# A change to a kernel

A Trainium2 kernel in raw Bass. Each change is traced through the code before it is run; then its result is given, and at the end why.

## The inputs

From the reference program:

~~~python
D_MODEL = 1024
BATCH = 1
SEQ = 256
DEPTH = 2
RMS_EPS = 1e-6
MASK_VALUE = -1e30
LB_FLOOR = 1e-20
ATT_DK = 64
ATT_HEADS = D_MODEL // (2 * ATT_DK)
ATT_DV = 2 * ATT_DK
ATT_QK_WIDTH = ATT_HEADS * 2 * ATT_DK
ATT_V_WIDTH = ATT_HEADS * ATT_DV
ATT_BLOCK = 128
POOL_WINDOWS = (2, 4, 8, 16)
POOL_GROUPS = 4
POOL_WIDTH = D_MODEL
POOL_GW = POOL_WIDTH // POOL_GROUPS
HGRN_DK = 128
HGRN_DV = 128
HGRN_HEADS = D_MODEL // HGRN_DV
HGRN_K_WIDTH = HGRN_HEADS * HGRN_DK
HGRN_V_WIDTH = HGRN_HEADS * HGRN_DV
HGRN_CHUNK = 64
N_BRANCHES = 3
IN_SIZES = (ATT_QK_WIDTH, ATT_QK_WIDTH, ATT_V_WIDTH, POOL_WIDTH,
            HGRN_K_WIDTH, HGRN_K_WIDTH, HGRN_V_WIDTH, HGRN_V_WIDTH, N_BRANCHES * D_MODEL)
IN_COLS = sum(IN_SIZES)
PEER_HEADS = 8
PEER_DQ = 256
PEER_DHALF = PEER_DQ // 2
PEER_NKEYS = 128
PEER_NEXPERTS = PEER_NKEYS * PEER_NKEYS
PEER_TOPK = 16
PEER_TOKEN_BLOCK = 128
kernel_name = "hybrid_diffattn_pool_hgrn2_peer_adaln"
_drawn_inputs = setup_inputs
def setup_inputs(seed: int = 0) -> dict:
    key = jax.random.key(seed)
    ks = jax.random.split(key, 19)
    D = D_MODEL
    def nrm(k, shape, scale):
        return jax.random.normal(k, shape, jnp.float32) * scale
    return {
        "x": nrm(ks[0], (BATCH, SEQ, D), 1.0),
        "c": nrm(ks[1], (BATCH, D), 1.0),
        "ada_w": nrm(ks[2], (DEPTH, D, 6 * D), 0.5 * D ** -0.5),
        "ada_b": nrm(ks[3], (DEPTH, 6 * D), 0.02),
        "norm_mix_g": 1.0 + nrm(ks[4], (DEPTH, D), 0.05),
        "w_in": nrm(ks[5], (DEPTH, D, IN_COLS), D ** -0.5),
        "diff_lambda": nrm(ks[6], (DEPTH, 4, ATT_DK), 0.1),
        "diff_subln_g": 1.0 + nrm(ks[7], (DEPTH, ATT_DV), 0.05),
        "pool_w": nrm(ks[8], (DEPTH, POOL_GROUPS, POOL_GW, POOL_GW), POOL_GW ** -0.5),
        "pool_scale": 1.0 + nrm(ks[9], (DEPTH, POOL_WIDTH), 0.05),
        "hgrn_lower_bounds": 1.0 + nrm(ks[10], (DEPTH, HGRN_K_WIDTH), 0.1),
        "hgrn_norm_g": 1.0 + nrm(ks[11], (DEPTH, HGRN_DV), 0.05),
        "w_out": nrm(ks[12], (DEPTH, D, D), D ** -0.5),
        "norm_ffn_g": 1.0 + nrm(ks[13], (DEPTH, D), 0.05),
        "peer_w_query": nrm(ks[14], (DEPTH, D, PEER_HEADS * PEER_DQ), D ** -0.5),
        "peer_sub_keys": nrm(ks[15], (DEPTH, 2, PEER_NKEYS, PEER_DHALF), PEER_DHALF ** -0.5),
        "peer_u": nrm(ks[16], (DEPTH, PEER_NEXPERTS, D), D ** -0.5),
        "peer_v": nrm(ks[17], (DEPTH, PEER_NEXPERTS, D), 1.0),
        "final_g": 1.0 + nrm(ks[18], (D,), 0.05),
    }
def setup_inputs(seed=0):
    import zlib
    import numpy as np
    out = dict(_drawn_inputs(seed))
    spreads = {}
    factors = {'hgrn_lower_bounds': 26.098}
    for name, (base, spread) in spreads.items():
        noise = np.random.default_rng([zlib.crc32(name.encode()), seed]).standard_normal(out[name].shape)
        drawn = base * np.exp(spread * noise) if base else spread * noise
        out[name] = __import__('jax').numpy.asarray(drawn.astype(out[name].dtype))
    for name, factor in factors.items():
        out[name] = (out[name] * factor).astype(out[name].dtype)
    return out
~~~

## The kernel

This version passes the check below. Parts that the changes do not touch are left out, as marked.

~~~python
import math
from contextlib import ExitStack
import concourse.bass as bass
from concourse import mybir
F32 = mybir.dt.float32
U32 = mybir.dt.uint32
U8 = mybir.dt.uint8
I32 = mybir.dt.int32
ALU = mybir.AluOpType
ACT = mybir.ActivationFunctionType
AX = mybir.AxisListType.X
P = 128
D = 1024
T = 256
NT = T // P
DEPTH = 2
KC = D // P
HEADS = 8
PAIRS = HEADS // 2
SECT = 11
AQ, AK, HQ, HF, PP, AV, HI, HG, ZA, ZP, ZR = range(SECT)
# ... lines 22 to 37 left out
HGROUPS = NT * GROUPS
LGROUPS = HEADS * HGROUPS
# ... lines 40 to 45 stand in the diff
G2_BLOCKS = 4
BIG = 2.0 ** 32
LN_BIG = 32 * math.log(2.0)
B_Z = (0, 1, 2)
B_S0, B_S1, B_LA, B_LB, B_O = 3, 4, 5, 6, 7
B_Q, B_SC = 0, 1
B_ACC = 4
# ... lines 53 to 59 stand in the diff
B_HQ = ((0, 2), (0, B_LB))
NTP = 17
NHTA = 15
# ... lines 63 to 69 stand in the diff
LAST_TILE = [max(i for i in range(2 * HEADS) if TILES[i][1] == t) for t in range(NT)]
LEAD = (LAST_TILE[0] + 1) * GROUPS + 4
# ... lines 72 to 79 left out
class Chain:
    def __init__(self, eng, sem):
        self.eng, self.sem, self.base, self.n = eng, sem, 0, 0
    def __call__(self, ins):
        ins.then_inc(self.sem, 1)
# ... lines 85 to 87 left out
def build(nc, x, c, ada_rows, ada_bcol, gain_col, w_in, diff_lambda, diff_subln_g, pool_w, pool_scale,
          bounds_col, hgrn_norm_g, w_out, peer_w_query, peer_sub_keys,
          peer_uv, final_g, out):
    with ExitStack() as ctx:
        def sb(name, shape, dt=F32):
            return ctx.enter_context(nc.sbuf_tensor(name, shape, dt))
        def sem(name):
            return ctx.enter_context(nc.semaphore(name))
        PS = ctx.enter_context(nc.psum_tensor("PS", [P, 8, 512], F32))
        def bank(b):
            return PS[:, b, :]
        xs = sb("xs", [P, NT, D])
        tok = sb("tok", [P, NT, D])
        hT = sb("hT", [P, KC, T])
        ada = sb("ada", [P, 4, D])
        braw = sb("braw", [P, 2, D])
        crow = sb("crow", [P, D])
        gain = crow[:]
        adac = sb("adac", [P, DEPTH, NFIRST])
        ccol = sb("ccol", [P, 2, 3, 2])
# ... lines 108 to 114 stand in the diff
        wbuf = [wall[:, j * WSZ:(j + 1) * WSZ] for j in range(2)]
        wz = [w.rearrange("p (k s n) -> p k s n", k=KC, s=SECT) for w in wbuf]
        wo_sb = wbuf[0][:, 0:KC * D].rearrange("p (k n) -> p k n", k=KC)
        pair_rows = [[wall[:, (SLOT0[b] + s) * 2 * D:(SLOT0[b] + s + 1) * 2 * D] for s in range(GROUP)]
# ... lines 119 to 127 left out
        early_rows = [ada[:, 1], ada[:, 2], ada[:, 3], braw[:, 0], braw[:, 1]]
        first = ([wbuf[1][:, i * 2 * D:(i + 1) * 2 * D].rearrange("p (b d) -> p b d", b=2) for i in range(5)]
# ... lines 130 to 151 left out
        def part(*shape):
            n = math.prod(shape)
            mix_at[0] += n
            a = mix[:, mix_at[0] - n:mix_at[0]]
            if len(shape) == 1:
                return a
            names = "abc"[:len(shape)]
            return a.rearrange(f"p ({' '.join(names)}) -> p {' '.join(names)}", **dict(zip(names, shape)))
        ssc = part(2, 384)
# ... lines 161 to 166 stand in the diff
        vrev = part(P)
        psc = part(2, P)
        subg = part(P)
        ng = part(P)
        mix_at[0] = 2 * KC * CH
        pwt = part(2, T)
        ga = part(2, P)
        gr = part(2, P)
        spair = part(2, 2, P)
        osb = part(4, P)
        iscr = mreg(1, 0, 400).bitcast(I32)
        fm = mreg(1, 400, LEVELS * P).rearrange("p (l n) -> p l n", l=LEVELS)
        wq = ([braw[:].rearrange("p b d -> p (b d)"), ring[0]]
              + [mix[:, i * KC * CH:(i + 1) * KC * CH] for i in range(NAHEAD)]
              + [tail] + [wall[:, b * 2 * D:(b + 1) * 2 * D] for b in QUERY_SLOTS])
        wqv = [w.rearrange("p (k n) -> p k n", k=KC) for w in wq]
        turn = sb("turn", [P, 2, P])
        ident, flip = turn[:, 0], turn[:, 1]
# ... lines 185 to 223 left out
        s_crow, s_firstd, s_col, s_a1 = sem("s_crow"), sem("s_firstd"), sem("s_col"), sem("s_a1")
# ... lines 225 to 237 left out
        s_cstv = sem("s_cstv")
        s_vc = sem("s_vc")
# ... lines 240 to 246 stand in the diff
        s_lamd, s_lame = sem("s_lamd"), sem("s_lame")
        s_smused = sem("s_smused")
# ... lines 249 to 260 left out
        s_A, s_atp, s_at, s_avp = sem("s_A"), sem("s_atp"), sem("s_at"), sem("s_avp")
# ... lines 262 to 277 left out
        s_half, s_part, s_parts, s_square = sem("s_half"), sem("s_part"), sem("s_parts"), sem("s_square")
        s_early_ms, s_early_rs, s_early = sem("s_early_ms"), sem("s_early_rs"), sem("s_early")
# ... lines 280 to 285 stand in the diff
            slots = range(lo // (2 * D), -(-(lo + SECT * P) // (2 * D)))
            return max([LAST_GROUP[b] for b in range(NBUF) for s in range(GROUP) if SLOT0[b] + s in slots],
                       default=LGROUPS - NBUF)
        def brow(v, n):
            return v.rearrange("(o n) -> o n", o=1).to_broadcast([P, n])
        def block_of(m, p):
            return m * 2 if p == 2 else m * 4 + (NFIRST + p * 2)
        def early_block(l, i):
            return (l, 2 * (HEADS * 3 - G2_BLOCKS + i)) if i < G2_BLOCKS else (l + 1, 2 * (HEADS - EARLY_BLOCKS[l] + i))
# ... lines 295 to 298 left out
        def _(sp):
            sp.dma_start(crow[:], brow(c[0], D)).then_inc(s_c, 16)
            def load_small(l):
                sp.dma_start(lamr[:], brow(diff_lambda[l].rearrange("a n -> (a n)"), 256)).then_inc(s_small, 16)
                sp.dma_start(subg[:], brow(diff_subln_g[l], P)).then_inc(s_small, 16)
                sp.dma_start(ng[:], brow(hgrn_norm_g[l], P)).then_inc(s_small, 16)
            def load_gain(v):
                sp.dma_start(gain, brow(v, D)).then_inc(s_gain, 16)
            def load_wq(l, h, done):
                sp.dma_start(wq[h], peer_w_query[l, h]).then_inc(done, 16)
            for i in range(NFIRST // 2):
                if i == 1:
                    sp.dma_start(xs[:], x[0].rearrange("(t p) d -> p t d", p=P)).then_inc(s_x, 16)
                elif i == 2:
                    sp.dma_start(bcol[:], ada_bcol).then_inc(s_cols[0], 16)
                    sp.dma_start(gcol[:], gain_col).then_inc(s_cols[1], 16)
                    sp.dma_start(col[:], bounds_col).then_inc(s_par, 16)
                sp.dma_start(first[i], ada_v[0][:, 2 * i:2 * i + 2, :]).then_inc(s_first[i], 16)
            for l in range(DEPTH):
                def load_w(h, j, chunks=range(KC)):
                    for k in chunks:
                        sp.dma_start(wz[j][:, k].rearrange("p s n -> p (s n)"),
                                     w_in[l, bass.ds(h, 1), k].rearrange("o p m -> p (o m)")).then_inc(s_w[j], 16)
# ... lines 322 to 328 left out
                def load_pool(g):
                    sp.dma_start(pwt[:], pool_w[l, bass.ds(g, 1), :, :].rearrange("o (h p) d -> p (o h) d", p=P)
                                 ).then_inc(s_pw, 16)
                    sp.dma_start(psc[:].rearrange("p a n -> p (a n)"),
                                 pool_scale[l:l + 1, bass.ds(g * T, T)].to_broadcast([P, T])).then_inc(s_pw, 16)
                def load_first_blocks():
                    n = len(early_rows)
                    for i in range(2 * EARLY_BLOCKS[0]):
# ... lines 337 to 340 left out
                        layer, j = early_block(0, i // 2)
                        sp.dma_start(early_rows[i % n], ada_v[layer][:, j + i % 2, :]).then_inc(s_eb[i % n], 16)
                def load_early_blocks(blocks):
                    for i in blocks:
                        b = BLOCK0[l] + i
                        layer, j = early_block(l, i)
                        for s in range(2):
# ... lines 348 to 350 left out
                            sp.dma_start(braw[:, s], ada_v[layer][:, j + s, :]).then_inc(s_b[s], 16)
                def load_blocks(m, which):
                    for p in which:
                        b = m * BLOCKS[l] + (BLOCK0[l] + EARLY_BLOCKS[l] + p)
                        layer = l + 1 if p == 2 else l
# ... lines 356 to 395 left out
                sp.wait_ge(s_z, UNITS * (HEADS * l + 7))
# ... lines 397 to 402 stand in the diff
                sp.dma_start(keys_raw, peer_sub_keys[l].rearrange("a k d -> k a d")).then_inc(s_keys, 16)
# ... lines 404 to 410 left out
                if l + 1 == DEPTH:
# ... lines 412 to 416 left out
            rows = out[0].rearrange("(t p) d -> p t d", p=P)
            sp.wait_ge(s_early, 1)
            sp.dma_start(rows[:, 0, :], tok[:, 0, :]).then_inc(s_out[0], 16)
            for hf in range(2):
                half = slice(hf * 512, (hf + 1) * 512)
                sp.wait_ge(s_fin, hf + 1)
                sp.dma_start(rows[:, 1, half], tok[:, 1, half]).then_inc(s_out[1 + hf], 16)
# ... lines 424 to 426 left out
        def _(pool):
            pc = Chain(pool, s_pc)
            pc(nc.gpsimd.memset(ident[:], 0.0))
            pc.sync()
            nc.gpsimd.affine_select(out=ident[:], in_=ident[:], compare_op=ALU.not_equal, fill=1.0, base=0,
# ... lines 432 to 477 left out
            for l in range(DEPTH):
# ... lines 479 to 493 left out
                for g in range(LGROUPS):
# ... lines 495 to 497 left out
                    if g == LEAD + NBUF + 1 and l + 1 < DEPTH:
                        pool.wait_ge(s_lead_ms, l + 1)
                        root(1, D, 0).then_inc(s_lead_rs, 1)
                    elif g == LEAD + NBUF + 1:
                        pool.wait_ge(s_early_ms, 1)
                        root(1, D, 0).then_inc(s_early_rs, 1)
# ... lines 504 to 512 left out
                    for s in range(GROUP):
                        k = q * GROUP + s
                        nc.gpsimd.indirect_dma_start(
                            out=pair_rows[b][s], out_offset=None, in_=uv_rows,
                            in_offset=bass.IndirectOffsetOnAxis(ap=idx[i % 2][:, k:k + 1], axis=0)).then_inc(s_uv[b], 16)
# ... lines 518 to 524 left out
        def _(act):
# ... lines 526 to 531 left out
            def evac_hT(l, b):
                act.wait_ge(s_tp, NTP * l + 4 + b + 1)
                nc.scalar.activation(hT[:, 2 * b:2 * b + 2, :].rearrange("p k t -> p (k t)"), bank(b),
                                     ACT.Copy).then_inc(s_hTa, 1)
# ... lines 536 to 543 left out
            for l in range(DEPTH):
# ... lines 545 to 563 left out
                H0 = HEADS * l
                def unit_ready(n, u):
                    act.wait_ge(s_z, (n + H0) * UNITS + (u + 1))
                def evac(n, j, u, g=None):
                    b = bank(B_Z[u % 3])
                    unit_ready(n, u)
                    if u == 0:
                        nc.scalar.mul(qk[j][:, 0, :], b[:, 0:T], 0.125)
                        nc.scalar.activation(qk[j][:, 1, :], b[:, T:2 * T], ACT.Copy).then_inc(s_zev, 1)
# ... lines 573 to 576 left out
                    elif u == 2:
                        nc.scalar.activation(pb[:, j, 16:16 + T], b[:, 0:T], ACT.Copy).then_inc(s_zev, 1)
# ... lines 579 to 588 left out
                def step(n, m, jm, g):
                    jn = 1 - jm
                    def log_forget(m):
                        act.wait_ge(s_F, m + (H0 + 1))
                        nc.scalar.activation(XD[:, 3, :], XD[:, 0, :], ACT.Ln).then_inc(s_ln, 1)
                    def decays(m):
                        act.wait_ge(s_D, m + (H0 + 1))
                        xf = XD.rearrange("p l t -> p (l t)")
                        nc.scalar.activation(xf, xf, ACT.Exp).then_inc(s_E, 1)
                    if n is not None:
                        log_forget(m)
                        if not (isinstance(n, int) and n < 2 and l == 0):
                            act.wait_ge(s_mix, n + (mixed(l) - 1))
                        evac(n, jn, 0)
                    act.wait_ge(s_mx, m + (H0 + 1))
# ... lines 604 to 610 left out
                    act.wait_ge(s_vrp, m + (H0 + 1))
                    nc.scalar.activation(vrev, bank(B_S0)[:, 384:512], ACT.Copy).then_inc(s_vr, 1)
                    if n is None:
                        act.wait_ge(s_q0c, l + 1)
                        nc.scalar.activation(q0c[:], bank(B_O)[:, 0:2], ACT.Copy).then_inc(s_q0cev, 1)
                        nc.scalar.activation(e4[jm][:, :, 3, :], last_unit()[:, :, 1, :], ACT.Sigmoid).then_inc(s_zev, 1)
                    if n is not None:
# ... lines 618 to 620 left out
                            act.wait_ge(s_pooled, g + (PAIRS * l + 1))
                        evac(n, jn, 2)
                        evac(n, jn, 3)
                        evac(n, jn, 4)
                        if isinstance(n, int) and n == HEADS - 1:
                            log_forget(n)
                            decays(n)
                            for b in range(2):
                                evac_hT(l, b)
                            unit_ready(n, 5)
                            nc.scalar.activation(av[jn], last_unit()[:, :, 0, :], ACT.Copy)
# ... lines 632 to 643 left out
                def turn_evac(k, t, done):
                    act.wait_ge(s_tp, NTP * l + done)
                    src = bank(B_TURN[0 if k == KC - 2 else 1 + t])[:, t * P:(t + 1) * P]
                    nc.scalar.activation(hT[:, k, t * P:(t + 1) * P], src, ACT.Copy).then_inc(s_hTa, 1)
# ... lines 648 to 650 left out
                nc.scalar.activation(left_sq, xs[:, 0, 0:512], ACT.Square, scale=1.0 / math.sqrt(D),
                                     accum_out=ms[:, 0:1]).then_inc(s_left_ms, 1)
                act.wait_ge(s_kt, l + 1)
                nc.scalar.activation(keysT.rearrange("p a d -> p (a d)"), bank(B_KEYS)[:, 0:256],
                                     ACT.Copy).then_inc(s_kte, 1)
                def state_evac(t):
                    for i in range(2):
                        act.wait_ge(s_tp, NTP * l + 14 + 2 * t + i)
                        nc.scalar.activation(hT[:, 4 * i:4 * i + 4, t * P:(t + 1) * P],
                                             bank(B_H[t][i]).rearrange("p (k n) -> p k n", k=4), ACT.Copy
# ... lines 661 to 678 left out
                def q_evac(h):
                    act.wait_ge(s_chunk, h + (HEADS * l + 1))
                    nc.scalar.activation(qT[h % 2].rearrange("p a t -> p (a t)"), bank(B_Q), ACT.Copy).then_inc(s_qev, 1)
# ... lines 682 to 739 left out
        def _(pe):
            mm = nc.tensor.matmul
# ... lines 742 to 749 left out
            for l in range(DEPTH):
                H0 = HEADS * l
# ... lines 752 to 762 left out
                def project_halves():
                    pe.wait_ge(s_qev, HEADS * l)
                    pe.wait_ge(s_scfree, len(TILES) * l)
                    for t in range(NT):
                        for k in range(KC):
# ... lines 768 to 777 left out
                            for u in range(3):
                                for i, s in enumerate(((AQ, AK), (HQ, HF), (PP,))[u]):
                                    o = i * T + t * P
                                    ins = mm(bank(B_Z[u])[:, o:o + P], wz[0][:, k, s, :], hT[:, k, t * P:(t + 1) * P],
                                             start=(t == 0 and k == 0 and i == 0), stop=(k == KC - 1), skip_group_check=True)
                                if t == NT - 1 and k == KC - 1:
                                    ins.then_inc(s_z, 1)
                def project_first():
                    for k in range(KC):
# ... lines 787 to 791 left out
                        for u in range(3):
                            for i, s in enumerate(((AQ, AK), (HQ, HF), (PP,))[u]):
                                ins = mm(bank(B_Z[u])[:, i * T:(i + 1) * T], wz[0][:, k, s, :], hT[:, k, :],
                                         start=(k == 0 and i == 0), stop=(k == KC - 1), skip_group_check=True)
                            if k == KC - 1:
                                ins.then_inc(s_z, 1)
                def project(n, j, u):
                    b = bank(B_Z[u % 3])
                    if u == 0:
                        pe.wait_ge(s_w[j], n * 64 + 48 * H0 if j == 0 else (n - 1) * 64 + (64 * H0 + 128))
                    pe.wait_ge(s_zev, (n + H0) * UNITS + (u - 2))
                    if u < 3:
                        for i, s in enumerate(((AQ, AK), (HQ, HF), (PP,))[u]):
                            for k in range(KC):
                                ins = mm(b[:, i * T:(i + 1) * T], wz[j][:, k, s, :], hT[:, k, :],
                                         start=(k == 0), stop=(k == KC - 1))
                    elif u in (3, 4):
                        t = u - 3
                        for k in range(KC):
                            ins = mm(b, hT[:, k, t * P:(t + 1) * P], wz[j][:, k, HI:ZP + 1, :],
                                     start=(k == 0), stop=(k == KC - 1))
                    else:
                        for t in range(NT):
                            for k in range(KC):
                                ins = mm(b[:, t * 256:(t + 1) * 256], hT[:, k, t * P:(t + 1) * P],
                                         wz[j][:, k, AV:ZR + 1:ZR - AV, :], start=(k == 0), stop=(k == KC - 1))
                    ins.then_inc(s_z, 1)
                def turn_chunk(k, t):
                    return nc.tensor.transpose(bank(B_TURN[0 if k == KC - 2 else 1 + t])[:, t * P:(t + 1) * P], tok[:, t, k * P:(k + 1) * P], ident[:])
                def out_proj(t, hf, chunks):
                    for k in chunks:
                        i = mm(bank(B_WO[t][hf]), hT[:, k, t * P:(t + 1) * P], wo_sb[:, k, hf * 512:(hf + 1) * 512],
                               start=(k == 0), stop=(k == KC - 1))
                    return i
                def scores(m, jm):
                    pe.wait_ge(s_zev, (m + H0) * UNITS + 1)
                    for a, b in enumerate((B_S0, B_S1)):
                        r = slice(64 * a, 64 * a + 64)
                        mm(bank(b)[:, 0:256], qk[jm][r, 0, P:T], qk[jm][r, 1, :], start=True, stop=True)
                        i = mm(bank(b)[:, 256:384], qk[jm][r, 0, 0:P], qk[jm][r, 1, 0:P], start=True, stop=True)
                    i.then_inc(s_sc, 1)
                def turn_values(m, jm):
                    pe.wait_ge(s_ms, m + (NR * l + 1))
                    pe.wait_ge(s_zev, (m + H0) * UNITS + 5)
                    mm(bank(B_S0)[:, 384:512], flip[:], vg[jm][:, 1, 0, :], start=True, stop=True).then_inc(s_vrp, 1)
                def levels(m, jm):
                    pe.wait_ge(s_X, m + (H0 + 1))
                    for lv in range(LEVELS + 1):
                        if lv == CROSS:
                            i = mm(bank(B_LB)[:, 384:512], XD[:, lv, 0:P], XD[:, lv, P:T], start=True, stop=True)
                            continue
                        b, o = (B_LA, lv * P) if lv < 4 else (B_LB, (lv - 4) * P)
                        mm(bank(b)[:, o:o + P], XD[:, lv, 0:P], XD[:, lv, P:T], start=True, stop=True)
                    for ck in range(2):
                        i = mm(bank(B_O)[:, ck * P:(ck + 1) * P], kk[:, ck * P:(ck + 1) * P],
                               hq[jm][:, ck * P:(ck + 1) * P], start=True, stop=True)
                    i.then_inc(s_lv, 1)
                def turn_weights(m):
                    pe.wait_ge(s_A, m + (H0 + 1))
                    pe.wait_ge(s_vr, m + (H0 + 1))
# ... lines 852 to 862 stand in the diff
                    mm(bank(B_S1)[:, P:2 * P], AT[:, 0, :], av[jm][:, 0, :], start=True, stop=False)
                    mm(bank(B_S1)[:, P:2 * P], AT[:, 1, :], av[jm][:, 1, :], start=False, stop=True
                       ).then_inc(s_avp, 1)
                def recur(m, jm):
                    mm(bank(B_O)[:, 0:P], AH[:, 0, :], vg[jm][:, 0, 0, :], start=True, stop=True)
                    mm(bank(B_O)[:, P:2 * P], AH[:, 1, :], vrev, start=True, stop=False)
                    mm(bank(B_O)[:, P:2 * P], AH[:, 2, :], vg[jm][:, 0, 0, :], start=False, stop=True
                       ).then_inc(s_op, 1)
                def pool_out(g, tiles=range(NT), done=s_y):
                    pe.wait_ge(s_pooled, g + (PAIRS * l + 1))
                    pe.wait_ge(s_pw, g * 32 + (32 * PAIRS * l + 32))
                    for t in tiles:
                        for hf in range(2):
                            i = mm(bank(B_O if done is s_y_rest else B_LA)[:, t * T:(t + 1) * T], pooled[:, hf, t * P:(t + 1) * P],
                                   pwt[:, hf, :], start=(hf == 0), stop=(hf == 1))
# ... lines 878 to 884 stand in the diff
                    for u in (1, 2, 3):
                        project(n, jn, u)
# ... lines 887 to 898 stand in the diff
                    project(n, jn, 5)
                def last_step():
# ... lines 901 to 903 left out
                    pe.wait_ge(s_zev, UNITS * (H0 + HEADS) - 1)
# ... lines 905 to 908 left out
                    for a in range(2):
                        for k in range(KC):
                            i = mm(bank(B_O)[:, a:a + 1], wqv[0][:, k, a * P:(a + 1) * P], acol[:, KC + k:KC + k + 1],
# ... lines 912 to 919 left out
                    pe.wait_ge(s_zev, UNITS * (H0 + HEADS))
# ... lines 921 to 925 left out
                    pe.wait_ge(s_AH, m + (H0 + 1))
# ... lines 927 to 964 left out
                def half_queries(h, t):
                    dst = bank(B_HQ[h][t])[:, 0:2 * P]
# ... lines 967 to 1014 left out
                def key_scores(i):
# ... lines 1016 to 1021 left out
                    for a in range(2):
                        o = (i % 2 * 2 + a) * P
                        ins = mm(bank(B_SC)[:, o:o + P], qT[h % 2][:, a, t * P:(t + 1) * P], keysT[:, a, :],
                                 start=True, stop=True)
                    ins.then_inc(s_psc, 1)
                def expert_sum(g):
# ... lines 1028 to 1030 left out
                    for s in range(GROUP):
                        for hf in range(2):
                            ins = mm(bank(B_ACC + 2 * t + hf), diag[:, b, s, :],
                                   pair_rows[b][s][:, D + hf * 512:D + (hf + 1) * 512], start=(i == FIRST_TILE[t] and g % GROUPS == 0 and s == 0),
                                   stop=(i == LAST_TILE[t] and g % GROUPS == GROUPS - 1 and s == GROUP - 1),
                                   skip_group_check=True)
                    ins.then_inc(s_vacc, 1)
                def expert_rows(g):
                    b = g % NBUF
                    for s in range(GROUP):
                        last = s == GROUP - 1
                        pe.wait_ge(s_diag if last else s_row_diag, LGROUPS * l + g + 1 if last else l + 1)
                        for hf in range(2):
                            ins = mm(bank(B_ACC + 2 + hf), diag[:, b, s, :],
                                     pair_rows[b][s][:, D + hf * 512:D + (hf + 1) * 512], start=False, stop=last,
# ... lines 1046 to 1058 stand in the diff
                        expert_sum(g)
                    else:
# ... lines 1061 to 1067 stand in the diff
                        half_queries(g - 1, 1).then_inc(s_chunk, 1)
                    if q in (2, 3) and i % 2 == 1 and i // 2 + 2 < HEADS:
# ... lines 1070 to 1072 left out
                    if g == LEAD + 9 and l + 1 < DEPTH:
                        pe.wait_ge(s_lead_tok, l + 1)
                        for half in range(2):
                            for k in range(4 * half, 4 * half + 4):
                                ins = nc.tensor.transpose(bank(B_LEAD[half])[:, k % 4 * P:(k % 4 + 1) * P],
                                                          tok[:, 0, k * P:(k + 1) * P], ident[:])
                            ins.then_inc(s_tp, 1)
        @block.vector
        def _(dve):
            v = nc.vector
            ch = Chain(dve, s_vc)
            def copy(o, i):
                return v.tensor_copy(o, i)
# ... lines 1086 to 1105 left out
            def constants():
# ... lines 1107 to 1116 left out
                ch(v.tensor_tensor(lbp[:], lbp[:], small[:, 32:40].unsqueeze(1).to_broadcast([P, 2, 8]), ALU.mult))
# ... lines 1118 to 1131 left out
                ch(copy(lmask[:], fm))
                ch(copy(iota16[:], iscr[:, 384:400]))
                ch(copy(nd[:, 256:384], iscr[:, 128:256]))
                copy(nd[:, 0:256], iscr[:, 0:256]).then_inc(s_cstv, 1)
                ch.sync()
                for g in range(4):
                    ch(sts(rc16[:, g, :], iota16[:], 1.0, float(WINDOWS[g]), ALU.add, ALU.min))
                ch.sync()
# ... lines 1140 to 1149 stand in the diff
                dve.wait_ge(s_rs, k + 1)
                ch(scale_rows(0))
                scale_rows(1).then_inc(s_tok, 1)
            def normed(k, t):
                dve.wait_ge(s_rs, k + 1)
                for c in (slice(0, 512), slice(512, D)):
                    ch(stt(tok[:, t, c], xs[:, t, c], rs[:, t:t + 1], ada[:, 2, c], ALU.mult, ALU.mult))
                    ch.sync()
                    v.tensor_tensor(tok[:, t, c], tok[:, t, c], ada[:, 1, c], ALU.add).then_inc(s_tok, 1)
            def evac_hT(l):
                for b in (2, 3):
                    dve.wait_ge(s_tp, NTP * l + b + 1)
                    for k in (2 * b, 2 * b + 1):
                        i = sts(hT[:, k, :], bank(B_S0 + b)[:, (k % 2) * T:(k % 2 + 1) * T], adac[:, l, KC + k:KC + k + 1],
# ... lines 1164 to 1168 left out
            for i in range(NFIRST // 2):
                if i == 5:
                    dve.wait_ge(s_cols[0], 16)
                    for l in range(DEPTH):
# ... lines 1173 to 1177 left out
                for j in range(2):
                    w = first[i][:, j, :]
                    ins = dot(w, w, crow[:], adac[:, 0, 2 * i + j:2 * i + j + 1])
                    if j == 0:
                        ch(ins)
                ins.then_inc(s_firstd, 1)
# ... lines 1184 to 1186 left out
            for l in range(DEPTH):
                H0 = HEADS * l
                if l == 0:
                    fold_cols(adac[:, l, :], l, 0, NFIRST).then_inc(s_a1, 1)
# ... lines 1191 to 1209 left out
                sts(subg[:], subg[:], 1.0 - lambda_init(l), None, ALU.mult, ALU.bypass).then_inc(s_mix, 1)
                def lanes(a, at, *dims):
# ... lines 1212 to 1220 stand in the diff
                    for s in range(2):
                        if l == 0:
# ... lines 1223 to 1226 left out
                            row = braw[:, s]
                            dve.wait_ge(s_b[s], (b - EARLY_BLOCKS[0]) * 16 + 16)
# ... lines 1229 to 1235 stand in the diff
                    b = h * BLOCKS[l] + (BLOCK0[l] + EARLY_BLOCKS[l] + p)
                    j = block_of(h, p)
                    for i in range(2):
                        dve.wait_ge(s_b[i], (b - EARLY_BLOCKS[0]) * 16 + 16)
                        dot(braw[:, i], braw[:, i], crow[:], ccol[:, jm, p, i:i + 1]).then_inc(s_bused, 1)
                    dve.wait_ge(s_bused, b * 2 + 2)
# ... lines 1242 to 1248 stand in the diff
                    for c, cols in enumerate((slice(0, P), slice(T - 1, P - 1, -1))):
                        ch(sts(kk[:, c * P:(c + 1) * P], e3[j][:, 2, cols], oml[:, l, bass.ds(h, 1)], dlt[:, l, bass.ds(h, 1)],
# ... lines 1251 to 1256 left out
                def gates_ready(h, units):
                    dve.wait_ge(s_zev, h * UNITS + (H0 * UNITS + units))
                def pool_gate(j):
                    ch(v.tensor_tensor(spair[:, :, j, :], e4[j][:, :, 2, :],
                                       psc[:, j:j + 1, :].to_broadcast([P, 2, P]), ALU.mult))
                def attend_gate(j):
                    ch(v.tensor_tensor(ga[:], e4[j][:, :, 1, :], subg[:].unsqueeze(1).to_broadcast([P, 2, P]), ALU.mult))
                def recur_gate(j):
                    return v.tensor_tensor(gr[:], e4[j][:, :, 0, :], vg[j][:, :, 1, :], ALU.mult)
                def recur_gains(j):
# ... lines 1267 to 1269 left out
                    return v.tensor_tensor(gr[:], gr[:], ng[:].unsqueeze(1).to_broadcast([P, 2, P]), ALU.mult)
# ... lines 1271 to 1278 left out
                def pool_sums(h, g):
                    dve.wait_ge(s_zev, h * UNITS + (H0 * UNITS + 3))
                    src = pb[:]
                    for k in range(4):
                        d, lo = 1 << k, (2 << k) - 1
                        dst = pt[k % 2]
# ... lines 1285 to 1287 left out
                        src = dst
# ... lines 1289 to 1295 left out
                def biased(h):
                    dve.wait_ge(s_sc, h + (H0 + 1))
# ... lines 1298 to 1304 left out
                def exponents(h):
                    dve.wait_ge(s_ln, h + (H0 + 1))
# ... lines 1307 to 1326 left out
                def difference(h):
                    dve.wait_ge(s_exp, h + (H0 + 1))
# ... lines 1329 to 1337 left out
                def decayed(h, j):
                    dve.wait_ge(s_E, h + (H0 + 1))
# ... lines 1340 to 1346 left out
                def turned(h):
                    dve.wait_ge(s_atp, h + (H0 + 1))
                    copy(AT.rearrange("p b q -> p (b q)"), bank(B_S0)[:, 0:384]).then_inc(s_at, 1)
                def assemble(h):
                    dve.wait_ge(s_lv, h + (H0 + 1))
# ... lines 1352 to 1369 left out
                def attended(h):
                    dve.wait_ge(s_avp, h + (H0 + 1))
                    ch(copy(osb[:, 0:2, :].rearrange("p a n -> p (a n)"), bank(B_S1)[:, 0:T]))
                def recurred(h):
                    dve.wait_ge(s_op, h + (H0 + 1))
                    ch(copy(osb[:, 2:4, :].rearrange("p a n -> p (a n)"), bank(B_O)[:, 0:T]))
                def squares():
                    ch.sync()
                    for i in range(4):
                        ins = dot(am[:, 0:P], osb[:, i, :], osb[:, i, :], ms[:, i:i + 1])
# ... lines 1380 to 1382 left out
                    ins.then_inc(s_ms, 1)
                def merge(h, j, g):
# ... lines 1385 to 1392 left out
                    if j == 1:
# ... lines 1394 to 1398 left out
                        mp = tok[:, :, bass.ds(g * T, T)]
                        i = v.tensor_tensor(mp, mp, sp2, ALU.add)
                    i.then_inc(s_mix, 1)
                def last_merge(h, g, t):
# ... lines 1403 to 1405 left out
                    ch(v.tensor_tensor(own, bank((B_LA, B_O)[t])[:, t * T:(t + 1) * T], own, ALU.mult))
# ... lines 1407 to 1414 left out
                def step(h, j, g):
# ... lines 1416 to 1425 left out
                    assemble(h)
# ... lines 1427 to 1436 stand in the diff
                    biased(h)
# ... lines 1438 to 1443 left out
                    assemble(h)
# ... lines 1445 to 1450 stand in the diff
                    biased(h + 1)
# ... lines 1452 to 1474 left out
                with dve.Fori(0, PAIRS - 1) as g:
                    ch.base, ch.n = g * MIX_CHAIN[l] + start, 0
                    step(g * 2, 0, g)
                    step(g * 2 + 1, 1, g)
                assert ch.n == MIX_CHAIN[l], ch.n
                ch.base, ch.n = 0, start + (PAIRS - 1) * MIX_CHAIN[l]
                last_pair(HEADS - 2, PAIRS - 1)
                def add_mixed(t):
                    for hf in range(2):
                        dve.wait_ge(s_wod, 4 * l + 2 * t + hf + 1)
                        c0 = hf * 512
                        ch(v.tensor_tensor(tok[:, t, c0:c0 + 512], bank(B_WO[t][hf]), ada[:, 0, c0:c0 + 512], ALU.mult))
                    ch.sync()
                    ch(v.tensor_tensor(xs[:, t, :], xs[:, t, :], tok[:, t, :], ALU.add))
# ... lines 1489 to 1494 stand in the diff
                        ch(v.tensor_tensor(tok[:, 0, c], bank(B_WO[0][hf]), ada[:, 0, c], ALU.mult))
# ... lines 1496 to 1499 left out
                    v.tensor_tensor_reduce(out=tok[:, 0, 512:D], in0=xs[:, 0, 512:D], in1=xs[:, 0, 512:D], scale=1.0 / D, scalar=0.0,
# ... lines 1501 to 1503 left out
                    for hf in range(2):
                        c = slice(hf * 512, (hf + 1) * 512)
                        ch(v.tensor_tensor(tok[:, 0, c], xs[:, 0, c], ada[:, 2, c], ALU.mult))
                    ch.sync()
                    dve.wait_ge(s_rs, NR * l + HEADS + 2)
                    for hf in range(2):
                        c = slice(hf * 512, (hf + 1) * 512)
                        stt(tok[:, 0, c], tok[:, 0, c], rs[:, 0:1], ada[:, 1, c], ALU.mult, ALU.add).then_inc(s_tok, 1)
                update_first()
                last_merge(HEADS - 1, PAIRS - 1, 1)
                def top8(vals, ids, src):
                    apart(dve)
                    ch(v.max(out=vals, in_=src))
                    ch.sync()
                    apart(dve)
                    ch(v.max_index(ids, vals, src))
                def top16(vals, ids, src, scratch, freed=None):
                    top8(vals[:, 0:8], ids[:, 0:8], src)
                    i = v.match_replace(out=scratch, in_to_replace=vals[:, 0:8], in_values=src, imm_value=-3.4e38)
                    if freed is None:
# ... lines 1524 to 1647 left out
                def add_experts(t):
                    dve.wait_ge(s_vacc, summed(l) + (LAST_TILE[t] + 1) * GROUPS)
                    for hf in range(2):
                        c0 = hf * 512
                        ch(v.tensor_tensor(tok[:, t, c0:c0 + 512], bank(B_ACC + 2 * t + hf), ada[:, 3, c0:c0 + 512], ALU.mult))
# ... lines 1653 to 1661 left out
                for g in range(LGROUPS):
                    i, q = g // GROUPS, g % GROUPS
                    if g == LEAD:
# ... lines 1665 to 1667 left out
                        if l + 1 < DEPTH:
# ... lines 1669 to 1671 left out
                    if g == LEAD + 7 and l + 1 == DEPTH:
# ... lines 1673 to 1675 left out
                    if g == LEAD + 7 and l + 1 < DEPTH:
                        fold_cols(adac[:, l + 1, :], l + 1, 0, NFIRST).then_inc(s_a1, 1)
                        dve.wait_ge(s_lead_rs, l + 1)
                        scale_rows(0).then_inc(s_lead_tok, 1)
                    if g + 1 < LGROUPS:
# ... lines 1681 to 1689 stand in the diff
                            route_half(i + 1, 0)
                        elif q == 1:
# ... lines 1692 to 1699 left out
            v.tensor_tensor_reduce(out=tok[:, 1, 512:D], in0=xs[:, 1, 512:D], in1=xs[:, 1, 512:D], scale=1.0 / D, scalar=0.0,
                                   op0=ALU.mult, op1=ALU.add, accum_out=ms[:, 3:4]).then_inc(s_parts, 1)
            dve.wait_ge(s_rs, NR * DEPTH + 1)
# ... lines 1703 to 1708 left out
def kernel(**inputs):
# ... lines 1710 to 1714 left out
    def columns(a, n):
        return a.reshape(DEPTH, n, P).transpose(2, 0, 1)
    gains = np.ones((DEPTH, 6, D), np.float32)
# ... lines 1718 to 1735 left out
~~~

## The check

Each version is built for the chip and then run in the instruction-level simulator with its race detector on. The run must end, and the outputs must be finite and agree with the reference within bounds. A version can fail by a data race, a semaphore race, a deadlock, NaN or inf, wrong values, a read of memory that it has not written, or a refusal by the build. The simulator fills memory that was never written with NaN and refuses most reads of bytes that still belong to an earlier tile.

## Change 1, to the kernel above

~~~diff
--- before.py
+++ after.py
@@ -40,6 +40,7 @@
 CH = 256
 NADA = 6 * D // P
 NFIRST = 2 * D // P
+ROWS = 4 * KC
 BLOCKS = (3, 2)
 BLOCK0 = (0, 3 * HEADS)
 EARLY_BLOCKS = (6, 4)
@@ -53,7 +54,6 @@
 B_WO = ((0, 1), (2, B_LB))
 B_KEYS = B_S1
 B_H = ((B_S0, B_LA), (2, B_LB))
-B_G2 = (B_S0, B_O)
 B_TURN = (B_S0, B_LA, B_O)
 B_LEAD = (B_S0, B_S1)
 B_REST = (B_LA, B_LB)
@@ -63,7 +63,7 @@
 NTOK = 5
 UNITS = 6
 NAHEAD = 3
-MIX_CHAIN = (160, 158)
+MIX_CHAIN = (152, 150)
 def lambda_init(layer):
     return 0.8 - 0.6 * math.exp(-0.3 * layer)
 TILES = [(0, 0)] + [(i // 2, 0) if i % 2 == 0 else (i // 2 - 1, 1) for i in range(2, 2 * HEADS)] + [(HEADS - 1, 1)]
@@ -108,7 +108,7 @@
         ecol = sb("ecol", [P, max(EARLY_BLOCKS), 2])
         bcol = sb("bcol", [P, DEPTH, NADA])
         gcol = sb("gcol", [P, DEPTH, NADA])
-        acol = sb("acol", [P, 3 * KC])
+        acol = sb("acol", [P, ROWS])
         q0c = sb("q0c", [P, 2])
         WSZ = KC * SECT * P
         wall = sb("wall", [P, 2 * WSZ + KC * CH])
@@ -161,6 +161,7 @@
         kk = part(T)
         bs = part(T + P)
         lamr = part(256)
+        arow = part(P)
         mix_at[0] = KC * CH
         am = part(384)
         AH = part(3, P)
@@ -240,7 +241,7 @@
         s_pc = sem("s_pc")
         s_pcol = sem("s_pcol")
         s_pexp = sem("s_pexp")
-        s_g2 = sem("s_g2")
+        s_rowed, s_bounce, s_rows = sem("s_rowed"), sem("s_bounce"), sem("s_rows")
         s_six, s_seven, s_six_rest, s_y_rest = sem("s_six"), sem("s_seven"), sem("s_six_rest"), sem("s_y_rest")
         s_q1, s_q1ev = sem("s_q1"), sem("s_q1ev")
         s_chunk = sem("s_chunk")
@@ -280,6 +281,7 @@
         s_fin = sem("s_fin")
         ada_v = [ada_rows[l].rearrange("(b p) d -> p b d", p=P) for l in range(DEPTH)]
         uv_rows = peer_uv.rearrange("l e d -> (l e) d")
+        bounce = nc.dram_tensor("bounce", (DEPTH, ROWS, P), F32, kind="Internal").ap()
         LAST_GROUP = [max(range(b, LGROUPS, NBUF)) for b in range(NBUF)]
         def freed_by(j, k):
             lo = (j * KC + k) * SECT * P
@@ -397,6 +399,10 @@
                 sp.dma_start(wo_sb, w_out[l].rearrange("(k p) n -> p k n", p=P)).then_inc(s_wo, 16)
                 sp.wait_ge(s_bused, 2 * (BLOCK0[l] + HEADS * BLOCKS[l]))
                 load_wq(l, 0, s_r[1])
+                sp.wait_ge(s_rowed, l + 1)
+                sp.dma_start(bounce[l], arow[0:ROWS, :]).then_inc(s_bounce, 16)
+                sp.wait_ge(s_bounce, 16 * (l + 1))
+                sp.dma_start(ada[:].rearrange("p a n -> p (a n)"), brow(bounce[l].rearrange("r n -> (r n)"), 4 * D)).then_inc(s_rows, 16)
                 sp.wait_ge(s_z, UNITS * HEADS * (l + 1))
                 load_wq(l, HEADS - 2, s_ahead)
                 sp.wait_ge(s_mix, mixed(l) + HEADS - 1)
@@ -852,11 +858,9 @@
                     for b in range(3):
                         i = nc.tensor.transpose(bank(B_S0)[:, b * P:(b + 1) * P], am[:, b * P:(b + 1) * P], ident[:])
                     i.then_inc(s_atp, 1)
-                def block_row(m, jm, p, dst):
-                    pe.wait_ge(s_col, m * 2 + (2 * H0 + G2_BLOCKS + p + 1))
-                    for i in range(2):
-                        mm(dst[:, i * P:(i + 1) * P], ccol[:, jm, p, i:i + 1].to_broadcast([P, P]), ident[:],
-                           start=True, stop=True)
+                def turn_columns():
+                    pe.wait_ge(s_col, (G2_BLOCKS + 2 * (HEADS - 2)) * (l + 1))
+                    mm(bank(B_S1)[0:ROWS, 384:512], acol[:], ident[:], start=True, stop=True)
                 def attend(m, jm):
                     pe.wait_ge(s_at, m + (H0 + 1))
                     mm(bank(B_S1)[:, 0:P], AT[:, 2, :], av[jm][:, 0, :], start=True, stop=True)
@@ -878,7 +882,6 @@
                     i.then_inc(done, 1)
                 def step(n, m, jm, g):
                     jn = 1 - jm
-                    rows = not isinstance(m, int)
                     project(n, jn, 0)
                     turn_values(m, jm)
                     scores(m, jm)
@@ -887,12 +890,10 @@
                     levels(m, jm)
                     turn_weights(m)
                     project(n, jn, 4)
-                    if rows:
-                        block_row(m, jm, 0, bank(B_S1)[:, 256:512])
+                    if isinstance(m, int):
+                        turn_columns()
                     attend(m, jm)
                     pe.wait_ge(s_AH, m + (H0 + 1))
-                    if rows:
-                        block_row(m, jm, 1, bank(B_O)[:, 256:512])
                     recur(m, jm)
                     if jm == 1:
                         pool_out(g)
@@ -1046,13 +1047,6 @@
                                      skip_group_check=True)
                             if last:
                                 ins.then_inc((s_half, s_vacc)[hf], 1)
-                def gate_rows():
-                    for i in range(G2_BLOCKS):
-                        for s in range(2):
-                            o = (i % 2 * 2 + s) * P
-                            ins = mm(bank(B_G2[i // 2])[:, o:o + P], ecol[:, i, s:s + 1].to_broadcast([P, P]), ident[:],
-                                     start=True, stop=True)
-                    ins.then_inc(s_g2, 1)
                 for g in range(LGROUPS):
                     i, q = g // GROUPS, g % GROUPS
                     if g + 1 < LGROUPS:
@@ -1061,7 +1055,6 @@
                         expert_rows(g)
                     if g == 0:
                         key_scores(1)
-                        gate_rows()
                     elif g == 1:
                         turn_state(1)
                     if g in (1, 2):
@@ -1140,10 +1133,10 @@
                 ch(v.reciprocal(rc16[:], rc16[:]))
                 dve.wait_ge(s_const, 3)
                 ch.sync()
-            def fold_cols(a, l, j, n):
+            def fold_cols(a, l, j, n, to=None):
                 ch(v.tensor_tensor(a, a, bcol[:, l, bass.ds(j, n)], ALU.add))
                 ch.sync()
-                return v.tensor_tensor(a, a, gcol[:, l, bass.ds(j, n)], ALU.mult)
+                return v.tensor_tensor(a if to is None else to, a, gcol[:, l, bass.ds(j, n)], ALU.mult)
             def scale_rows(t):
                 return sts(tok[:, t, :], xs[:, t, :], rs[:, t:t + 1], None, ALU.mult, ALU.bypass)
             def scaled(k):
@@ -1212,9 +1205,6 @@
                     return bass.AP(a.tensor, a.offset + at, [list(a.ap[0])] + [list(d) for d in dims])
                 def lview(a, lv):
                     return a.rearrange("p (b w m) -> p b w m", w=2, m=1 << lv)
-                def block_out(h, jm, p, src):
-                    ch(copy(acol[:, bass.ds(h * 4 + p * 2, 2)], ccol[:, jm, p, :]))
-                    ch(copy(ada[:].rearrange("p a n -> p (a n)")[:, bass.ds(h * 512 + p * 256, 256)], src))
                 def early_dots(i):
                     b = BLOCK0[l] + i
                     layer, j = early_block(l, i)
@@ -1229,7 +1219,7 @@
                         dot(row, row, crow[:], ecol[:, i, s:s + 1]).then_inc(s_bused, 1)
                     dve.wait_ge(s_bused, b * 2 + 2)
                     if i < G2_BLOCKS:
-                        fold_cols(ecol[:, i, :], layer, j, 2).then_inc(s_col, 1)
+                        fold_cols(ecol[:, i, :], layer, j, 2, acol[:, 3 * KC + 2 * i:3 * KC + 2 * i + 2]).then_inc(s_col, 1)
                     else:
                         ch(copy(adac[:, layer, j:j + 2], ecol[:, i, :]))
                 def block_dots(h, jm, p):
@@ -1242,7 +1232,7 @@
                     if p == 2:
                         ch(copy(adac[:, l + 1, bass.ds(j, 2)], ccol[:, jm, p, :]))
                     else:
-                        fold_cols(ccol[:, jm, p, :], l, j, 2).then_inc(s_col, 1)
+                        fold_cols(ccol[:, jm, p, :], l, j, 2, acol[:, bass.ds(h * 4 + p * 2, 2)]).then_inc(s_col, 1)
                 def forget(h, j):
                     dve.wait_ge(s_zev, h * UNITS + (H0 * UNITS + 2))
                     ch(sts(XD[:, 2, :], e3[j][:, 1, :], oml[:, l, bass.ds(h, 1)], lbm[:, l, bass.ds(h, 1)], ALU.mult, ALU.add))
@@ -1427,10 +1417,8 @@
                     if BLOCKS[l] == 3:
                         block_dots(h, j, 2)
                     attended(h)
-                    block_out(h, j, 0, bank(B_S1)[:, 256:512])
                     forget(h + 1, 1 - j)
                     recurred(h)
-                    block_out(h, j, 1, bank(B_O)[:, 256:512])
                     squares()
                     merge(h, j, g)
                 def last_pair(h, g):
@@ -1445,6 +1433,7 @@
                     forget(h + 1, 1)
                     attended(h)
                     recurred(h)
+                    copy(arow[0:ROWS, :], bank(B_S1)[0:ROWS, 384:512]).then_inc(s_rowed, 1)
                     squares()
                     exponents(h + 1)
                     merge(h, 0, g)
@@ -1489,6 +1478,7 @@
                     ch.sync()
                     mean_squares((t,))
                 def update_first():
+                    dve.wait_ge(s_rows, 16 * (l + 1))
                     for hf in range(2):
                         c = slice(hf * 512, (hf + 1) * 512)
                         dve.wait_ge(s_wod, 4 * l + hf + 1)
@@ -1681,9 +1671,6 @@
                         dot_group(g + 1)
                     if g == 0:
                         normed(NR * l + HEADS + 2, 1)
-                        dve.wait_ge(s_g2, l + 1)
-                        for hf in range(2):
-                            ch(copy(ada[:, 3, hf * 512:(hf + 1) * 512], bank(B_G2[hf])))
                         dve.wait_ge(s_tok, NTOK * l + 5)
                     if i + 1 < len(TILES):
                         if q == 0:
~~~

### Trace

1. The diff, in order.
- `ROWS = 4 * KC` = 32; `B_G2` goes; `MIX_CHAIN` drops from (160, 158) to (152, 150).
- `acol` grows from 24 to 32 columns; new `arow = part(P)` in mix region 0; `s_g2` gives way to `s_rowed`, `s_bounce`, `s_rows`; new DRAM tensor `bounce` (2, 32, 128).
- SP: `arow` to `bounce[l]`, then a broadcast of it to all of `ada`.
- PE: `block_row` becomes `turn_columns` (bank `B_S1`, rows 0:32, columns 384:512), run only for integer `m`; `gate_rows` goes.
- DVE: `fold_cols` gains `to`; `block_out` goes; early and block folds write `acol`; the last pair copies PSUM to `arow`; `update_first` waits on `s_rows`; the g == 0 copy to `ada[:, 3]` goes with its `s_g2` wait.

2. Is every `acol` column written before the matmul reads it? Heads 0, 2 and 5 write columns `h*4 + p*2`: 0..3, 8..11, 20..23, so the six looped heads fill 0..23. Early blocks write `3*KC + 2*i`: 24, 26, 28, 30, two each, filling 24..31. The sum is 32 = ROWS.

3. Does the wait cover these writes? `pe.wait_ge(s_col, (G2_BLOCKS + 2 * (HEADS - 2)) * (l + 1))` is 16, then 32. Each layer increments `s_col` 4 times for early blocks and 2 × 6 times for blocks. The removed wait gave 10 + 4 + 1 + 1 = 16 at m=5, p=1, the same total. The increment is on the final multiply, which now writes `acol`. The sum inside `fold_cols` passes `ch.sync()` before that multiply reads it. Closed.

4. Layout: `mm(bank(B_S1)[0:ROWS, 384:512], acol[:], ident[:])` has a [128, 32] stationary and a [128, 128] moving operand, and gives row r = column r of `acol`. Flattened, `bounce[l]` places it at r*128. The old code placed (h, p, i) at h*512 + p*256 + i*128, which is (4h+2p+i)*128. Blocks 16..39 land in `ada` rows 0..2. Early index 2*(24-4+i) covers 40..47, the eight chunks that the old g == 0 copies put in `ada[:, 3]`. Values and positions agree.

5. Does `isinstance(m, int)` select exactly one trip? The removed flag `rows = not isinstance(m, int)` had to be true for the six heads with block dots; those are loop expressions. The DVE loop covers `PAIRS - 1` pairs and `last_pair(HEADS - 2, ...)` starts at 6. The final PE `step` call is in left-out lines; the printed counts fit one integer call, m=6, with head 7 in `last_step`.

6. PSUM hazards on bank 4. At m=6 `turn_columns` follows `turn_weights`, which waits on `s_A` for head 6. That signal follows the softmax chain: `biased` read the score banks earlier, and `difference` works behind `s_exp`. DVE next reads bank 4 in `attended`, after `s_avp`. Could it read while `turn_columns` writes? The increment sits on the last `attend` matmul, and the Trainium skill (TensorE page) states that matmuls start and complete in program order. The new matmul is therefore finished.
`start=True` clears has-written bits of quadrant 0 in the bank, but no group is open there: scores were closed and `attend` starts its own with `start=True`. Its [P, 2P] group comes afterwards and keeps its data in disjoint columns.

7. The reverse direction: can PE write bank 4 for head 7 while DVE copies `bank(B_S1)[0:ROWS, 384:512]`? `turn_values(7)` waits for `s_ms` at 7 + NR*l + 1, which needs `squares()` of head 6. In `last_pair` the copy stands before `squares()`. The copy has no chain increment, so the `ch.sync()` that opens `squares()` does not cover it, but VectorE is a strict FIFO, and the `s_ms` increment sits on a later VectorE instruction. The multiple dots of `squares` come afterwards. The order inside `last_step` is partly left out; `attended` has the same need, with `s_ms` its printed signal to PE. No failure is visible.

8. `arow` space: region 0 holds 768 + 256 + 384 + 256 = 1664 elements, now 1792, under `KC * CH` = 2048. It aliases `wq[2]`, `mix[:, 0:2048]`. That query load must follow the region's live data; SP waits `sp.wait_ge(s_bounce, 16 * (l + 1))` before any subsequent load, so `arow` has been read out. In layer 1 the old `wq[2]` has been consumed long before. An alias by an unseen `mreg(0, ...)` cannot be checked.

9. DMA order: the `bounce` write waits for `s_rowed`, whose increment is on the copy. The read of `bounce` waits for the full 16 or 32, as the DMA page requires for a dependent DMA. Only one DMA uses each semaphore at a time. `update_first` waits `s_rows` at 16, then 32, before its first `ada` read; `add_mixed(1)`, `normed` and `add_experts` follow on DVE. The DMA broadcast has [128, 4096] on both sides.

10. Does the broadcast overwrite live `ada`? In layer 0, rows 1..3 served `early_rows`; their dots precede the folds that `s_col` counts. In layer 1, the last layer-0 reads are the chained multiplies in `add_last`, long before the second `s_rowed`. Row 3 is now filled before the expert phase instead of at g == 0. A scratch such as `left_sq` or `keys_raw` placed in row 3 would break it; their definitions are left out and no printed line puts them there.

11. Deadlock: SP stops at `s_rowed` after `wo_sb` and `load_wq(l, 0, s_r[1])`. The DVE copy needs `s_avp` and `s_op` for head 6, hence PE's projection of head 7. Could head 7's weights be behind the stop? They use `wbuf[1]`; `wo_sb` fills `wbuf[0]`, and the hidden loops come before. What printed SP lines follow are head 6's query load (waiting for all of head 7's units) and the keys (waiting for merge 6). Neither can feed PE step 6. The copy precedes `merge(h, 0, g)`, and SP then reaches its `s_mix` wait. No cycle.

12. Chain count: `block_out` issued two `ch` calls, twice per step, two steps per trip: 8. 160 - 8 = 152 and 158 - 8 = 150. `fold_cols` keeps its single `ch`; the assert holds. The `arow` copy does not use the chain.

13. PE reads of `acol` for `q0c` in `last_step` use columns 8..15. The old copies were chained on DVE; now the writes carry `s_col`, and PE has already waited for all 16 in `turn_columns`. Layer 1's early folds touch columns 24..31 after DVE's `s_avp` wait of layer 0, which the matmul precedes. `ccol` now has no PE reader, so the old PE read hazard is gone.

14. Removed `s_g2`: PE no longer writes banks 3 and 7 at g == 0 and DVE no longer reads them, so that pair leaves together. The printed next wait, `s_tok`, has no part in it. A hidden dependence on the PE knowledge it gave is not shown. The new operands are legal: the PSUM copy is fp32 at partition 0 on VectorE, DMA touches only SBUF and DRAM, and SBUF grows 32 bytes per partition. Whether `dram_tensor(...).ap()` is accepted is not stated by the Trainium skill.

15. Weighing: no certain fault is found. The riskiest access is the DMA into all of `ada`, above all row 3; `sp.wait_ge(s_rowed, l + 1)` closes it against earlier DVE readers and `dve.wait_ge(s_rows, 16 * (l + 1))` against later ones. Remaining risk is an unseen alias of row 3 or `arow`, giving a race or wrong values. The forecast is a pass.

Verdict before the run: it passes the check (chance of passing: 82 in 100).

### Result

The version passed the check. It also gave the right result on a Trainium2 chip.

## Why change 1 passed

A near version failed with a data race:

~~~text
PsumBankConflict: PSUM bank conflict (core 0): Activation READ(PS) and the earlier PE WRITE(PS) both use PSUM bank 4, partitions 0-31, and nothing orders them: the earlier instruction is PE instruction #754 and engine Activation is only synchronized with PE instructions through #751.
Prior Instruction I-6452 :  PE Matmult out=[dt.float32@PS_set+2176:[[4096, 128], [1, 128]]] in=[dt.float32@M_set+3200:[[6656, 128], [1, 128]], dt.float32@wall_set+24256:[[24576, 128], [1, 128]]] start_tensor_calc=False stop_tensor_calc=True tile_size=(128, 128) tile_position=(0, 0)  update:S[s_avp]++1
[cut]
~~~

From that version to this one:

~~~diff
--- before.py
+++ after.py
@@ -242,5 +242,5 @@
         s_pcol = sem("s_pcol")
         s_pexp = sem("s_pexp")
-        s_turned, s_rowed, s_bounce, s_rows = sem("s_turned"), sem("s_rowed"), sem("s_bounce"), sem("s_rows")
+        s_rowed, s_bounce, s_rows = sem("s_rowed"), sem("s_bounce"), sem("s_rows")
         s_six, s_seven, s_six_rest, s_y_rest = sem("s_six"), sem("s_seven"), sem("s_six_rest"), sem("s_y_rest")
         s_q1, s_q1ev = sem("s_q1"), sem("s_q1ev")
@@ -630,6 +630,4 @@
                         evac(n, jn, 4)
                         if isinstance(n, int) and n == HEADS - 1:
-                            act.wait_ge(s_turned, l + 1)
-                            nc.scalar.activation(arow[0:ROWS, :], bank(B_S1)[0:ROWS, 384:512], ACT.Copy).then_inc(s_rowed, 1)
                             log_forget(n)
                             decays(n)
@@ -863,5 +861,5 @@
                 def turn_columns():
                     pe.wait_ge(s_col, (G2_BLOCKS + 2 * (HEADS - 2)) * (l + 1))
-                    mm(bank(B_S1)[0:ROWS, 384:512], acol[:], ident[:], start=True, stop=True).then_inc(s_turned, 1)
+                    mm(bank(B_S1)[0:ROWS, 384:512], acol[:], ident[:], start=True, stop=True)
                 def attend(m, jm):
                     pe.wait_ge(s_at, m + (H0 + 1))
@@ -1436,4 +1434,5 @@
                     attended(h)
                     recurred(h)
+                    copy(arow[0:ROWS, :], bank(B_S1)[0:ROWS, 384:512]).then_inc(s_rowed, 1)
                     squares()
                     exponents(h + 1)
~~~

The easiest place to break is the new read of bank 4, rows 0 to 31, columns 384:512, while PE still uses that bank. In the near version ACT waits only on `s_turned`, incremented by `turn_columns`; PE then goes on to `attend`, whose only wait, on `s_at`, is for a DVE copy and not for ACT's read. The message says Activation is synchronized through PE #751, while #754 updates `s_avp`. That is the last of `attend`'s three matmuls, which fits #751 being `turn_columns`. Its output at 2176 is 4 * 512 + 128, columns 128:256 of bank 4, so the columns are disjoint and the bank still conflicts.

The PSUM page states the rule: two engines may not use one bank and 32-partition quadrant at once, whichever columns they touch. The message applies it.

Here the copy to `arow` stands on DVE behind `attended(h)`, whose `dve.wait_ge(s_avp, h + (H0 + 1))` orders it after all three matmuls and, as PE matmuls complete in order, after `turn_columns`. On the other side it precedes `squares()`, whose `s_ms` increment gates `turn_values` of head 7 before the next writes in `B_S1`. No chip run of the near version is shown; this one gave the right result on a chip.

The trace in hindsight. The forecast was right. Step 6 decided it, with step 7 for the reverse direction: the `s_avp` wait before the copy, the `s_ms` wait before head 7's writes. The final ranking put the DMA into `ada` first, whereas the near version broke at bank 4.

Steps 5, 7, 8, 10, 11 and 13 rest partly on left-out lines: the integer PE call, `last_step`, the other users of mix region 0, aliases of `ada[:, 3]`, SP's earlier loads, and where the early folds are called. The pass settles that `dram_tensor(...).ap()` builds, that the simulator found no race through those aliases, and that nothing deadlocks.

To carry over. When a PSUM read is added or moved to another engine, check that its wait covers every later matmul the producer issues into the same bank and quadrant without waiting for the read, not only the one whose columns are read, and that the next writer waits for the read.
